# A change to a kernel

A Trainium2 kernel in Tile for eight cores. Each change is traced through the code before it is run; then its result is given, and at the end why.

## The inputs

From the reference program:

~~~python
D_MODEL = 1024
BATCH = 1
SEQ = 512
DEPTH = 2
CHUNK = 64
HEAD_DIM = 64
QBLOCK = 128
ROPE_THETA = 10000.0
EPS = 1e-6
NEG = -1e30
A_HEADS = 8
IDX_HEADS = 4
IDX_DIM = 64
IDX_TOPK_MAX = 256
B_HEADS = 8
B_PAST_CHUNKS = 8
B_REL_CLIP = 256
C_HEADS = 8
D_HEADS = 8
D_KV_HEADS = 2
D_GROUP = D_HEADS // D_KV_HEADS
D_WINDOW = 128
D_WINDOW_CHUNKS = -(-D_WINDOW // CHUNK)
D_FF = 2816
CONV_WIDTH = 3
N_EVEN = (DEPTH + 1) // 2
N_ODD = DEPTH // 2
EVEN_SPLITS = (A_HEADS * HEAD_DIM, A_HEADS * HEAD_DIM, A_HEADS * HEAD_DIM,
               IDX_HEADS * IDX_DIM, IDX_DIM, IDX_HEADS,
               B_HEADS * HEAD_DIM, B_HEADS * HEAD_DIM, B_HEADS * HEAD_DIM)
ODD_SPLITS = (C_HEADS * HEAD_DIM, C_HEADS * HEAD_DIM, C_HEADS * HEAD_DIM, C_HEADS,
              D_HEADS * HEAD_DIM, D_KV_HEADS * HEAD_DIM, D_KV_HEADS * HEAD_DIM)
EVEN_IN = sum(EVEN_SPLITS)
ODD_IN = sum(ODD_SPLITS)
EVEN_OUT = (A_HEADS + B_HEADS) * HEAD_DIM
_drawn_inputs = setup_float32
def setup_float32(seed: int = 0) -> dict:
    key = jax.random.key(0)
    ks = jax.random.split(key, 17)
    f32 = jnp.float32
    nrm = lambda k, shape, s: jax.random.normal(k, shape, f32) * s
    return {
        'x': nrm(ks[0], (BATCH, SEQ, D_MODEL), 1.0),
        'norm_mix_g': 1.0 + nrm(ks[1], (DEPTH, D_MODEL), 0.1),
        'norm_ffn_g': 1.0 + nrm(ks[2], (DEPTH, D_MODEL), 0.1),
        'norm_out_g': 1.0 + nrm(ks[3], (D_MODEL,), 0.1),
        'even_w_in': nrm(ks[4], (N_EVEN, D_MODEL, EVEN_IN), D_MODEL ** -0.5),
        'even_w_out': nrm(ks[5], (N_EVEN, EVEN_OUT, D_MODEL), EVEN_OUT ** -0.5),
        'idx_k_ln_g': 1.0 + nrm(ks[6], (N_EVEN, IDX_DIM), 0.1),
        'idx_k_ln_b': nrm(ks[7], (N_EVEN, IDX_DIM), 0.02),
        'rel_bias': nrm(ks[8], (N_EVEN, B_HEADS, 2 * B_REL_CLIP + 1), 0.5),
        'odd_w_in': nrm(ks[9], (N_ODD, D_MODEL, ODD_IN), D_MODEL ** -0.5),
        'odd_w_out': nrm(ks[10], (N_ODD, ODD_OUT, D_MODEL), ODD_OUT ** -0.5),
        'forget_b': jax.random.uniform(ks[11], (N_ODD, C_HEADS), f32, 1.0, 5.0),
        'sinks': nrm(ks[12], (N_ODD, D_HEADS), 1.0),
        'ffn_w_up': nrm(ks[13], (DEPTH, D_MODEL, 2 * D_FF), D_MODEL ** -0.5),
        'ffn_conv_w': nrm(ks[14], (DEPTH, CONV_WIDTH, 2 * D_FF), CONV_WIDTH ** -0.5),
        'ffn_conv_b': nrm(ks[15], (DEPTH, 2 * D_FF), 0.02),
        'ffn_w_down': nrm(ks[16], (DEPTH, D_FF, D_MODEL), D_FF ** -0.5),
    }
def setup_float32(seed=0):
    import zlib
    import numpy as np
    out = dict(_drawn_inputs(seed))
    spreads = {}
    factors = {'idx_k_ln_b': 4.264, 'sinks': 8.0}
    for name, (base, spread) in spreads.items():
        noise = np.random.default_rng([zlib.crc32(name.encode()), seed]).standard_normal(out[name].shape)
        drawn = base * np.exp(spread * noise) if base else spread * noise
        out[name] = jnp.asarray(drawn.astype(out[name].dtype))
    for name, factor in factors.items():
        out[name] = (out[name] * factor).astype(out[name].dtype)
    return out
def setup_inputs():
    return {k: jnp.asarray(v).astype(jnp.bfloat16) for k, v in setup_float32(0).items()}
~~~

## The kernel

This version passes the check below. Parts that the changes do not touch are left out, as marked.

~~~python
import numpy as np
import ml_dtypes
from concourse import mybir, bass
BF = mybir.dt.bfloat16
F32 = mybir.dt.float32
AF = mybir.ActivationFunctionType
ALU = mybir.AluOpType
AX = mybir.AxisListType
RG = [list(range(8))]
NEG = -1e30
EPS = 1e-6
FP = 118
STAG = 5
WAIT0 = 6
WAIT1 = 2
MASKWAIT = 1
PE_G = True
PE_U = True
def input_shard_spec():
    c = ("core_a", "core_b", "hbm")
    return {
        "norm_ffn_g": (None, c),
        "even_w_out": (None, None, c),
        "odd_w_out": (None, None, c),
        "ffn_w_down": (None, None, c),
        "forget_b": (None, c),
        "sinks": (None, c),
        "rel_bias": (None, c, None),
    }
def _tables():
    inv = 1.0 / (10000.0 ** (np.arange(0, 64, 2, dtype=np.float32) / 64))
    ang = np.arange(512, dtype=np.float32)[:, None] * inv[None, :]
    c, s = np.cos(ang), np.sin(ang)
    return np.concatenate([c, c, -s, s], axis=1).astype(np.float32)
def kernel(tc, ins, outs):
    nc = tc.nc
# ... lines 37 to 42 left out
    p = np.arange(128)
    ident_np = np.eye(128, dtype=np.float32)
    tri_np = (p[:, None] <= p[None, :]).astype(np.float32)
    causal_np = np.where(p[None, :] <= p[:, None], 0.0, NEG).astype(np.float32)
# ... lines 47 to 56 left out
    with (
        tc.sbuf_pool(name="wt", bufs=1) as wt,
        tc.sbuf_pool(name="gx", bufs=1) as gx,
        tc.sbuf_pool(name="wk", bufs=2) as wk,
        tc.sbuf_pool(name="sm", bufs=4) as sm,
        tc.psum_pool(name="psum", bufs=8) as psp,
        tc.tile_pool(name="dr", bufs=1, space=bass.MemoryType.DRAM) as dr,
    ):
        maskG = gx.tile([128, 3, 512], BF, name="maskG")
        yG = [gx.tile([128, 8, 128], BF, name=f"yG{b}") for b in range(4)]
        Gx = [[gx.tile([128, 8, 65], F32, name=f"G{b}{i}") for i in range(2)] for b in range(4)]
        aG = [gx.tile([128, 8, 3, 128], BF, name=f"aG{b}") for b in range(4)]
        allg = [maskG[:]] + [t[:] for t in yG] + [t[:] for g in Gx for t in g] + [t[0:FP] for t in aG]
        with tc.collective(replica_groups=RG, shared_outs=allg, sems=33) as cc:
            body(locals())
def body(v):
    tc, nc, ins, out, pid, cc = (v[k] for k in ("tc", "nc", "ins", "out", "pid", "cc"))
    wt, wk, sm, psp, dr = (v[k] for k in ("wt", "wk", "sm", "psp", "dr"))
    maskG, yG, Gx, aG = (v[k] for k in ("maskG", "yG", "Gx", "aG"))
    rope_d, adm_d, cbf_d, tri_d, ropeb_d = (v[k] for k in ("rope_d", "adm_d", "cbf_d", "tri_d", "ropeb_d"))
    dma = nc.sync.dma_start
    nsem = [0]
    def gather(dst, src, pattern, **sizes):
        s = cc.sems[nsem[0]]
        nsem[0] += 1
        inc = cc.remote_dma_broadcast_einops(dst, src, remote_sem=s, repeat=pattern, sizes=sizes or None)
        cc.wait_inc(s, inc, acquire=[dst])
    ixc = tc.sbuf_pool(name="ix", bufs=1)
    ix = ixc.__enter__()
    xpc = tc.sbuf_pool(name="xp", bufs=1)
    xp = xpc.__enter__()
    xt = xp.tile([128, 4, 1024], BF, name="xt")
    cbf = wt.tile([128, 896], BF, name="cbf")
    gv = wt.tile([12, 128], BF, name="gv")
# ... lines 91 to 99 left out
    rdram = dr.tile([1, 768], BF, name="rdram")
    adma(out=rdram[0:1, 0:513], in_=ins["rel_bias"][0])
    adma(out=rdram[0:1, 513:768].rearrange("o (i u) -> o i u", u=1), in_=bass.AP(ins["rel_bias"], 512, [[513, 1], [0, 255], [1, 1]]))
    wi0 = ix.tile([128, 8, 324], BF, name="wi0")
    dma(out=wi0[:], in_=ins["even_w_in"][0][:, 1536:1860].rearrange("(a p) d -> p a d", p=128))
    lnr = ix.tile([128, 2, 64], BF, name="lnr")
# ... lines 106 to 108 left out
    tC = ix.tile(B4, F32, name="tC")
    tD = ix.tile(B4, F32, name="tD")
    rope = ix.tile([128, 4, 128], F32, name="rope")
    dma(out=rope[:], in_=rope_d[:, :].rearrange("(b p) d -> p b d", p=128))
    ropeq = ix.tile([48, 128], F32, name="ropeq")
    adm = ix.tile([128, 256], BF, name="adm")
    nc.gpsimd.memset(adm[:], 0.0)
    gvo = wt.tile([4, 128], BF, name="gvo")
    dma(out=gvo[0:1, :], in_=ins["norm_mix_g"][1:2, bass.ds(pid * 128, 128)])
# ... lines 118 to 122 left out
    win = [wt.tile([128, 8, 384], BF, name="win0"), wt.tile([128, 8, 385], BF, name="win1")]
    def load_cols(dst, src, off):
        n = dst.shape[-1]
        dma(out=dst, in_=src[:, bass.ds(off, n)].rearrange("(a p) d -> p a d", p=128))
    ropeb = wt.tile([128, 4, 128], BF, name="ropeb")
    dma(out=ropeb[:], in_=ropeb_d[:, :].rearrange("(b p) d -> p b d", p=128))
    dma(out=cbf[:, 128:896], in_=cbf_d[:, 128:896])
    cv = wt.tile([16, 354], BF, name="cv")
# ... lines 131 to 136 left out
    xo = wt.tile([128, 4, 128], BF, name="xo")
    dma(out=xo[:], in_=ins["x"][0][:, bass.ds(pid * 128, 128)].rearrange("(b p) d -> p b d", p=128))
    toep = wt.tile([128, 512], BF, name="toep")
    dma(out=toep[:], in_=bass.AP(rdram[:].tensor, rdram[:].offset + 129, [[1, 128], [1, 512]]))
    wup, wdn = [None, None], [None, None]
    def load_out(name, t):
        src = ins[name][0]
        dma(out=t[0:64], in_=src[0:512, :].rearrange("(a p) d -> p a d", p=64))
        dma(out=t[64:128], in_=src[512:1024, :].rearrange("(a p) d -> p a d", p=64))
    def load_up(l, pool):
        wup[l] = pool.tile([128, 8, 2, 354], BF, name=f"wup{l}")
        nc.gpsimd.memset(wup[l][:, :, :, 352:354], 0.0)
        for g in range(2):
            dma(out=wup[l][:, :, g, 0:352], in_=ins["ffn_w_up"][l][:, bass.ds(pid * 352 + 2816 * g, 352)].rearrange("(a p) d -> p a d", p=128))
    def load_dn(l, pool):
        wdn[l] = pool.tile([128, 8, 3, 128], BF, name=f"wdn{l}")
        src = ins["ffn_w_down"][l].rearrange("(r f) d -> r f d", r=8)
        for r in range(8):
            dma(out=wdn[l][0:117, r], in_=src[r, 0:351, :].rearrange("(p m) d -> p m d", m=3))
        dma(out=wdn[l][117:118, :, 0, :], in_=src[:, 351:352, :].rearrange("r o d -> o r d"))
    wout = [wt.tile([128, 8, 128], BF, name=f"wout{l}") for l in range(2)]
# ... lines 158 to 165 left out
    fb = wt.tile([128, 1], BF, name="fb")
    dma(out=fb[:], in_=bass.AP(ins["forget_b"], 0, [[0, 128], [1, 1]]))
    sk = wt.tile([1, 1], BF, name="sk")
    dma(out=sk[:], in_=ins["sinks"][:, :])
    tri = wt.tile([128, 128], F32, name="tri")
# ... lines 171 to 174 left out
    onesb = wt.tile([128, 128], BF, name="onesb")
    nc.vector.memset(onesb[:], 1.0)
    mhalf = wt.tile([128, 4], F32, name="mhalf")
    nc.vector.memset(mhalf[:], -0.5)
    onesf = wt.tile([128, 128], F32, name="onesf")
    nc.vector.memset(onesf[:], 1.0)
    tpx = psp.tile([128, 1024], BF, name="tp", tag="ps")
    nc.tensor.transpose(tpx[:, 0:8], gv[0:8, :], cbf[0:8, 0:8])
    gcol = wt.tile([128, 8], F32, name="gcol")
    nc.vector.tensor_scalar(out=gcol[:], in0=tpx[:, 0:8], scalar1=32.0, scalar2=None, op0=ALU.mult)
    G0 = wt.tile([128, 4, 8, 128], BF, name="G0")
    ss0 = wt.tile([128, 4], F32, name="ss0")
    rs0 = wt.tile([128, 4], F32, name="rs0")
    hqa = wt.tile([128, 8, 48], BF, name="hqa")
    for b in range(4):
        tp = psp.tile([128, 1024], BF, name="tp", tag="ps")
# ... lines 191 to 199 left out
    for b in range(4):
        junk = wk.tile([128, 1024], BF, name="ob")
# ... lines 202 to 212 left out
    def rope_ops(eng, dst, x, tab, shape, name, dt):
        A = (xq if dt == F32 else wk).tile([128] + shape, dt, name=name + "A")[:x.shape[0]]
        B = (xq if dt == F32 else wk).tile([128] + shape, dt, name=name + "B")[:x.shape[0]]
        bc = lambda t, n: t.unsqueeze(1).to_broadcast([x.shape[0], shape[0], n])
        eng.tensor_tensor(out=A, in0=x, in1=bc(tab[:, 0:64], 64), op=ALU.mult)
        eng.tensor_tensor(out=B[:, :, 0:32], in0=x[:, :, 32:64], in1=bc(tab[:, 64:96], 32), op=ALU.mult)
        eng.tensor_tensor(out=B[:, :, 32:64], in0=x[:, :, 0:32], in1=bc(tab[:, 96:128], 32), op=ALU.mult)
        eng.tensor_tensor(out=dst, in0=A, in1=B, op=ALU.add)
    def emit_index():
        pki = psp.tile([128, 512], F32, name="pm", tag="ps")
# ... lines 223 to 225 left out
        pq = psp.tile([128, 512], F32, name="pm", tag="ps")
        for a in range(8):
            nc.tensor.matmul(pq[0:48, 0:324], lhsT=hqa[:, a, :], rhs=wi0[:, a, :], start=(a == 0), stop=(a == 7))
        tpc = psp.tile([128, 1024], BF, name="tp", tag="ps")
# ... lines 230 to 232 left out
        ksum = sm.tile([128, 4], F32, name="ksum")
        nc.vector.tensor_reduce(out=ksum[:], in_=pk3, axis=AX.X, op=ALU.add)
        kc = ix.tile(B4, F32, name="kc")
        nc.vector.scalar_tensor_tensor(out=kc[:], in0=ksum[:].unsqueeze(2).to_broadcast(B4), scalar=-1.0 / 64, in1=pk3, op0=ALU.mult, op1=ALU.add)
        ksq = ix.tile(B4, F32, name="ksq")
        kg = ix.tile(B4, F32, name="kg")
# ... lines 239 to 241 left out
        kB = ix.tile(B4, F32, name="kB")
        pool.tensor_tensor(out=kB[:, :, lo], in0=kg[:, :, hi], in1=rope[:, :, 64:96], op=ALU.mult)
        pool.tensor_tensor(out=kB[:, :, hi], in0=kg[:, :, lo], in1=rope[:, :, 96:128], op=ALU.mult)
        kA = ix.tile(B4, F32, name="kA")
        nc.vector.tensor_tensor(out=kA[:], in0=kg[:], in1=rope[:, :, 0:64], op=ALU.mult)
        nc.vector.tensor_scalar(out=ss0[:], in0=ss0[:], scalar1=1024 * EPS, scalar2=None, op0=ALU.add)
        ve = sm.tile([128, 4], F32, name="ve")
        kvar = sm.tile([128, 4], F32, name="kvar")
        nc.vector.tensor_reduce(out=kvar[:], in_=ksq[:], axis=AX.X, op=ALU.add)
        nc.vector.tensor_scalar(out=ve[:], in0=ss0[:], scalar1=EPS, scalar2=None, op0=ALU.mult)
        qib = xq.tile([48, 4, 64], BF, name="qib")
        rqA = xq.tile([48, 4, 64], F32, name="rqA")
        rqB = xq.tile([48, 4, 64], F32, name="rqB")
# ... lines 255 to 257 left out
        krs = sm.tile([128, 4], F32, name="krs")
# ... lines 259 to 265 left out
        wq = sm.tile([128, 4], F32, name="wq")
        pool.memset(wq[:], 0.0)
        kib = xq.tile(B4, BF, name="kib")
# ... lines 269 to 272 left out
        tpq = psp.tile([128, 1024], BF, name="tp", tag="ps")
        for i in range(4):
            nc.tensor.transpose(tpq[0:64, 48 * i:48 * i + 48], qib[:, i], cbf[0:48, 0:48])
        tpk = psp.tile([128, 1024], BF, name="tp", tag="ps")
        for b in range(4):
            nc.tensor.transpose(tpk[0:64, 128 * b:128 * b + 128], kib[:, b], ident)
        kiT = xq.tile([64, 512], BF, name="kiT")
        qiT = xq.tile([64, 4, 64], BF, name="qiT")
# ... lines 281 to 284 left out
        sc = xq.tile([128, 256], F32, name="score")
        for h in range(4):
            ps = psp.tile([128, 512], F32, name="pss", tag="ps")
            for u in range(2):
                nc.tensor.matmul(ps[64 * u:64 * u + 64, 0:256], lhsT=qiT[:, h, :], rhs=kiT[:, 256 * u:256 * u + 256], start=True, stop=True)
            rl = xq.tile([128, 256], F32, name="rl", bufs=2)
# ... lines 291 to 293 left out
    def topk(sc, kA):
        scw = xq.tile([128, 256], F32, name="scw")
        tv = xq.tile([128, 128], F32, name="tv")
        for it in range(16):
            src = sc if it == 0 else scw
            t8 = tv[:, 8 * it:8 * it + 8]
            nc.vector.max(out=t8, in_=src[:])
            yield
            if it < 15:
                nc.vector.match_replace(out=scw[:], in_to_replace=t8, in_values=src[:], imm_value=-3e38)
                yield
        hi_v = tv[64:128, :]
        rev = bass.AP(hi_v.tensor, hi_v.offset + 127, [list(hi_v.ap[0]), [-1, 128]])
        mm = xq.tile([64, 128], F32, name="mm")
        nc.vector.tensor_tensor(out=mm[:], in0=tv[0:64, :], in1=rev, op=ALU.max)
        yield
        thr = sm.tile([128, 1], F32, name="thr")
        nc.vector.tensor_reduce(out=thr[0:64], in_=mm[:], axis=AX.X, op=ALU.min)
        yield
        nc.vector.tensor_copy(out=thr[64:128], in_=thr[0:64])
        yield
        gt = kA[:].rearrange("p b d -> p (b d)")
        eq = xq.tile([128, 256], F32, name="eq")
        cg = sm.tile([128, 1], F32, name="cg")
        ce = sm.tile([128, 1], F32, name="ce")
        nc.vector.tensor_scalar(out=gt, in0=sc[:], scalar1=thr[:], scalar2=0.0, op0=ALU.is_gt, op1=ALU.add, accum_out=cg[:])
        nc.vector.tensor_scalar(out=eq[:], in0=sc[:], scalar1=thr[:], scalar2=0.0, op0=ALU.is_equal, op1=ALU.add, accum_out=ce[:])
        off = sm.tile([128, 1], F32, name="off")
        nc.vector.tensor_tensor(out=off[0:64], in0=cg[0:64], in1=cg[64:128], op=ALU.add)
        nc.vector.tensor_scalar(out=gt, in0=gt, scalar1=-NEG, scalar2=NEG, op0=ALU.mult, op1=ALU.add)
        nc.vector.tensor_tensor(out=off[64:128], in0=off[0:64], in1=ce[0:64], op=ALU.add)
        yield
        nc.vector.tensor_tensor_scan(out=scw[:], data0=eq[:], data1=eq[:], initial=off[:], op0=ALU.add, op1=ALU.bypass)
        yield
        nc.vector.scalar_tensor_tensor(out=eq[:], in0=scw[:], scalar=128.0, in1=eq[:], op0=ALU.is_le, op1=ALU.mult)
        yield
        mk = wt.tile([128, 256], BF, name="mk")
        nc.vector.scalar_tensor_tensor(out=mk[:], in0=eq[:], scalar=-NEG, in1=gt, op0=ALU.mult, op1=ALU.add)
        s_ = cc.sems[nsem[0]]
        nsem[0] += 1
        inc = 0
        for h in range(2):
            inc += cc.remote_dma_broadcast_einops(maskG[:, :, 256 * h:256 * h + 256], mk[64 * h:64 * h + 48, :], remote_sem=s_, repeat="R (b j) k -> S (R j) b k", sizes=dict(b=3))
        cc.wait_inc(s_, inc, acquire=[maskG[:]])
    def emit_hres():
        tpx = psp.tile([128, 1024], BF, name="tp", tag="ps")
        for b in range(4):
            nc.tensor.transpose(tpx[:, 128 * b:128 * b + 128], xo[:, b, :], ident)
        nc.tensor.transpose(tpx[:, 512:515], gvo[0:3, :], cbf[0:3, 0:3])
        nc.scalar.copy(out=hres[:], in_=tpx[:, 0:512])
        nc.scalar.activation(out=gown[:], in_=tpx[:, 512:515], func=AF.Copy, scale=32.0)
    hres = wt.tile([128, 512], F32, name="hres")
    gown = wt.tile([128, 3], F32, name="gown")
    cvT = wt.tile([128, 3, 16], F32, name="cvT")
    GS = [g for g, on in ((0, PE_G), (1, PE_U)) if on]
    diag = [wt.tile([128, max(len(GS), 1), 3, 4, FP], BF, name=f"diag{l}") for l in range(2)]
    def build_diag(l, eng):
        for gi, g in enumerate(GS):
            for m in range(3):
                for t in range(4):
                    r = (l * 3 + t) * 2 + g if t < 3 else 12 + 2 * l + g
                    eng.tensor_scalar(out=diag[l][0:FP, gi, m, t, :], in0=ident[0:FP, 0:FP], scalar1=cvT[0:FP, m, r:r + 1], scalar2=1.0, op0=ALU.mult, op1=ALU.mult)
                    yield
    qT = [wt.tile([128, 512], BF, name=f"qT{l}") for l in range(2)]
    kT = [wt.tile([128, 512], BF, name=f"kT{l}") for l in range(2)]
    qkv = [wt.tile([128, 4, 384], BF, name=f"qkv{l}") for l in range(2)]
    hs = [wt.tile([128, 6, 514], BF, name=f"hs{l}") for l in range(2)]
    for l in range(2):
        nc.gpsimd.memset(hs[l][:, :, 0:2], 0.0)
    nlf = wt.tile([128, 4], F32, name="nlf")
    nlfs = wt.tile([128, 4], F32, name="nlfs")
    negF = wt.tile([33, 512], BF, name="negF")
    nc.gpsimd.memset(negF[:], 0.0)
    def mm_in(l, b, G):
        ps = psp.tile([128, 512], F32, name="pm", tag="ps")
        N = 384 + l
        for a in range(8):
            nc.tensor.matmul(ps[:, 0:N], lhsT=G[:, a, 0:128], rhs=win[l][:, a, 0:N], start=(a == 0), stop=(a == 7))
        return ps
    def in_proj(l, b, G, rs):
        ps = mm_in(l, b, G)
        yield
        yield from pace(5)
        if l == 1:
            z = sm.tile([128, 1], F32, name="z")
            nc.vector.scalar_tensor_tensor(out=z[:], in0=ps[:, 384:385], scalar=rs, in1=fb[:], op0=ALU.mult, op1=ALU.add)
        nc.scalar.activation(out=qkv[l][:, b, :], in_=ps[:, 0:384], func=AF.Copy, scale=rs)
        yield
        if l == 1:
            mz = sm.tile([128, 1], F32, name="mz")
            nc.vector.tensor_scalar(out=mz[:], in0=z[:], scalar1=0.0, scalar2=None, op0=ALU.min)
            az = sm.tile([128, 1], F32, name="az")
            nc.scalar.activation(out=az[:], in_=z[:], func=AF.Abs)
            u = sm.tile([128, 1], F32, name="u")
            nc.scalar.activation(out=u[:], in_=az[:], func=AF.Exp, scale=-1.0)
            ln = sm.tile([128, 1], F32, name="ln")
            nc.scalar.activation(out=ln[:], in_=u[:], func=AF.Ln, bias=1.0)
        x = qkv[l][:, b, 0:256].rearrange("p (s h d) -> p s h d", s=2, h=2)[:, :, l, :]
        rope_ops(nc.vector if l else nc.gpsimd, x, x, ropeb[:, b, :], [2, 64], "rp", BF)
        yield
        if l == 0:
            yield from pace(2)
        tp = psp.tile([128, 1024], BF, name="tp", tag="ps")
        nc.tensor.transpose(tp[:, 0:128], qkv[l][:, b, 0:128], ident)
        nc.tensor.transpose(tp[:, 128:256], qkv[l][:, b, 128:256], ident)
        yield
        if l == 0:
            nc.scalar.activation(out=qT[l][:, 128 * b:128 * b + 128], in_=tp[:, 0:128], func=AF.Copy, scale=0.125)
        else:
            nc.vector.tensor_scalar(out=qT[l][:, 128 * b:128 * b + 128], in0=tp[:, 0:128], scalar1=0.125, scalar2=None, op0=ALU.mult)
        nc.scalar.copy(out=kT[l][:, 128 * b:128 * b + 128], in_=tp[:, 128:256])
        if l == 1:
            nc.vector.tensor_tensor(out=nlf[:, b:b + 1], in0=ln[:], in1=mz[:], op=ALU.subtract)
            yield
            pf = psp.tile([128, 512], F32, name="pa", tag="ps")
            if b:
                nc.tensor.matmul(pf[0:1, 0:128], lhsT=nlfs[:, b - 1:b], rhs=onesf[:], start=True, stop=False)
            nc.tensor.matmul(pf[0:1, 0:128], lhsT=nlf[:, b:b + 1], rhs=tri[:], start=(b == 0), stop=True)
            if b == 0:
                nc.vector.tensor_copy(out=nlfs[:, 0:1], in_=nlf[:, 0:1])
            else:
                nc.vector.tensor_tensor(out=nlfs[:, b:b + 1], in0=nlfs[:, b - 1:b], in1=nlf[:, b:b + 1], op=ALU.add)
            yield
            cols = slice(128 * b, 128 * b + 128)
            nc.vector.tensor_copy(out=negF[0:1, cols], in_=pf[0:1, 0:128])
            nc.vector.tensor_tensor(out=negF[32:33, cols], in0=pf[0:1, 0:128], in1=negF[0:1, cols], op=ALU.subtract)
        yield
    def scores(l, b, hd):
        s = psp.tile([128, 512], F32, name="pss", tag="ps")
        p0 = 64 * hd
        n = 128 * (b + 1)
        nx, k0 = n, 0
        qs = qT[l][p0:p0 + 64, 128 * b:128 * b + 128]
        if l == 0 and hd == 0:
            msk = chunkm if b == 0 else maskG[:, b - 1, 0:n]
            nc.tensor.matmul(s[:, 0:n], lhsT=qs, rhs=kT[l][p0:p0 + 64, 0:n], start=True, stop=False)
            nc.tensor.matmul(s[:, 0:n], lhsT=ident, rhs=msk, start=False, stop=True)
        elif l == 0:
            nc.tensor.matmul(s[:, 0:n], lhsT=qs, rhs=kT[l][p0:p0 + 64, 0:n], start=True, stop=False)
            for c in range(b + 1):
                d = b - c
                nc.tensor.matmul(s[:, 128 * c:128 * c + 128], lhsT=toep[:, 128 * d:128 * d + 128], rhs=anti, start=False, stop=(c == b))
        elif hd == 0:
            nc.tensor.matmul(s[:, 0:n], lhsT=qs, rhs=kT[l][p0:p0 + 64, 0:n], start=True, stop=False)
            nc.tensor.matmul(s[:, n - 128:n], lhsT=ident, rhs=causal, start=False, stop=False)
            nc.tensor.matmul(s[:, 0:n], lhsT=onesb[0:33, :], rhs=negF[:, 0:n], start=False, stop=True)
        else:
            k0 = max(b - 1, 0)
            n = 128 * (b + 1 - k0)
            nx = n + 1
            nc.tensor.matmul(s[:, 0:n], lhsT=ident, rhs=winm[:, 256 - n:256], start=True, stop=False)
            nc.tensor.matmul(s[:, 0:n], lhsT=qs, rhs=kT[l][p0:p0 + 64, 128 * k0:128 * k0 + n], start=False, stop=False)
            nc.tensor.matmul(s[:, n:n + 1], lhsT=onesb[0:1, :], rhs=sk[:], start=False, stop=True)
        return s, n, nx, k0
    def attend(l, b, heads, y, act_scale=False):
        sc = []
        for hd in heads:
            sc.append(scores(l, b, hd))
            yield
        Ps = []
        rsum = sm.tile([128, 2], F32, name="rsum", bufs=8)
        for i, (s, n, nx, k0) in enumerate(sc):
            mx = sm.tile([128, 1], F32, name="mx")
            nc.vector.tensor_reduce(out=mx[:], in_=s[:, 0:nx], axis=AX.X, op=ALU.max, negate=True)
            P = wk.tile([128, 520], BF, name="P", bufs=3)
            nc.scalar.activation(out=P[:, 0:nx], in_=s[:, 0:nx], func=AF.Exp, bias=mx[:], accum_out=rsum[:, i:i + 1])
            Ps.append(P)
            yield
        yield
        tp = psp.tile([128, 1024], BF, name="tp", tag="ps")
        PT = wk.tile([128, 1024], BF, name="PT", bufs=3)
        c0 = 0
        for i, (s, n, nx, k0) in enumerate(sc):
            for k in range(n // 128):
                nc.tensor.transpose(tp[:, c0 + 128 * k:c0 + 128 * k + 128], Ps[i][:, 128 * k:128 * k + 128], ident)
            c0 += n
        yield
        nc.scalar.copy(out=PT[:, 0:c0], in_=tp[:, 0:c0])
        ri = sm.tile([128, 2], F32, name="ri")
        nc.vector.reciprocal(out=ri[:, 0:len(heads)], in_=rsum[:, 0:len(heads)])
        yield
        o = psp.tile([128, 512], F32, name="pa", tag="ps")
        c0 = 0
        for i, (s, n, nx, k0) in enumerate(sc):
            hd, nb = heads[i], n // 128
            for k in range(nb):
                nc.tensor.matmul(o[:, 64 * i:64 * i + 64], lhsT=PT[:, c0 + 128 * k:c0 + 128 * k + 128], rhs=qkv[l][:, k0 + k, 256 + 64 * hd:320 + 64 * hd], start=(k == 0), stop=(k == nb - 1))
            c0 += n
        yield
        for i, hd in enumerate(heads):
            if act_scale:
                nc.scalar.activation(out=y[:, 64 * hd:64 * hd + 64], in_=o[:, 64 * i:64 * i + 64], func=AF.Copy, scale=ri[:, i:i + 1])
            else:
                nc.vector.tensor_scalar(out=y[:, 64 * hd:64 * hd + 64], in0=o[:, 64 * i:64 * i + 64], scalar1=ri[:, i:i + 1], scalar2=None, op0=ALU.mult)
        yield
    def send_y(b, y):
        tp = psp.tile([128, 1024], BF, name="tp", tag="ps")
        nc.tensor.transpose(tp[:, 0:128], y[:], ident)
        yield
        ym = wk.tile([128, 128], BF, name="ym")
        nc.scalar.copy(out=ym[:], in_=tp[:, 0:128])
        gather(yG[b][:], ym[:], "R p f -> S p R f")
        for _ in range(WAIT[0]):
            yield
    def send_h(b, gc, G):
        msg = wk.tile([128, 65], F32, name="msg")
        h = hres[:, 128 * b:128 * b + 128]
        sq = wk.tile([128, 128], BF, name="sq")
        nc.scalar.activation(out=sq[:], in_=h, func=AF.Square)
        nc.vector.tensor_scalar(out=msg[:, 0:64].bitcast(BF), in0=h, scalar1=gc, scalar2=None, op0=ALU.mult)
        yield
        ps = psp.tile([128, 512], F32, name="pa", tag="ps")
        nc.tensor.matmul(ps[:, 0:1], lhsT=sq[:], rhs=onesb[:, 0:1], start=True, stop=True)
        yield
        nc.vector.tensor_scalar(out=msg[:, 64:65], in0=ps[:, 0:1], scalar1=128 * EPS, scalar2=None, op0=ALU.add)
        gather(G[:], msg[:], "R p f -> S p R f")
        for _ in range(WAIT[0]):
            yield
    def out_proj(l, b):
        o = psp.tile([128, 512], F32, name="pa", tag="ps")
        for a in range(8):
            nc.tensor.matmul(o[:, 0:128], lhsT=wout[l][:, a, :], rhs=yG[b][:, a, :], start=(a == 0), stop=(a == 7))
        yield
        hb = hres[:, 128 * b:128 * b + 128]
        nc.vector.tensor_tensor(out=hb, in0=o[:, 0:128], in1=hb, op=ALU.add)
    def rstd(G):
        ss = sm.tile([128, 1], F32, name="ss")
        nc.vector.tensor_reduce(out=ss[:], in_=G[:, :, 64:65].rearrange("p a b -> p (a b)"), axis=AX.X, op=ALU.add)
        r = sm.tile([128, 1], F32, name="rstd", bufs=8)
        nc.gpsimd.tensor_tensor(out=r[:], in0=ss[:], in1=mhalf[:, 0:1], op=ALU.pow)
        return r[:]
    def ffn(l, b, Gf):
        G = Gf[:].bitcast(BF)
        c0 = 2 + 128 * b
        def up(g):
            ps = psp.tile([128, 512], F32, name="pm", tag="ps")
            for m in range(3):
                for a in range(8):
                    nc.tensor.matmul(ps[0:FP, 128 * m:128 * m + 128], lhsT=wup[l][:, a, g, m:354:3], rhs=G[:, a, 0:128], start=(a == 0), stop=(a == 7))
            return ps
        def evac(g, ps):
            nc.vector.tensor_tensor(out=hs[l][0:FP, 3 * g:3 * g + 3, c0:c0 + 128], in0=ps[0:FP, 0:384].rearrange("p (w f) -> p w f", w=3),
                                    in1=rb[0:FP].unsqueeze(1).to_broadcast([FP, 3, 128]), op=ALU.mult)
        def conv(g):
            cp = psp.tile([128, 512], F32, name="pm", tag="ps")
            for m in range(3):
                ccv = cp[0:FP, 128 * m:128 * m + 128]
                for t in (3, 0, 1, 2):
                    src = onesb[0:FP, :] if t == 3 else hs[l][0:FP, 3 * g + m, 128 * b + t:128 * b + t + 128]
                    nc.tensor.matmul(ccv, lhsT=diag[l][0:FP, GS.index(g), m, t, :], rhs=src, start=(t == 3), stop=(t == 2))
            return cp
        while lock[0] not in (None, b):
            yield
        lock[0] = b
        def tap(g, m, t):
            r = (l * 3 + t) * 2 + g
            return hs[l][0:FP, 3 * g + m, 128 * b + t:128 * b + t + 128], cvT[0:FP, m, r:r + 1]
        def conv_vec(g):
            cp = wk.tile([128, 384], F32, name=f"cp{g}")
            for m in range(3):
                src, w = tap(g, m, 2)
                nc.scalar.activation(out=cp[0:FP, 128 * m:128 * m + 128], in_=src, func=AF.Identity, scale=w, bias=cvT[0:FP, m, 12 + 2 * l + g:13 + 2 * l + g])
            yield
            for m in range(3):
                for t in (1, 0):
                    src, w = tap(g, m, t)
                    cs = cp[0:FP, 128 * m:128 * m + 128]
                    nc.vector.scalar_tensor_tensor(out=cs, in0=src, scalar=w, in1=cs, op0=ALU.mult, op1=ALU.add)
            return cp
        rs = rstd(Gf)
        p0 = up(0)
        yield
        dgr = wk.tile([128, 128], BF, name="dgr")
        nc.vector.tensor_scalar(out=dgr[:], in0=ident, scalar1=rs, scalar2=None, op0=ALU.mult)
        rp = psp.tile([128, 512], F32, name="pa", tag="ps")
        nc.tensor.matmul(rp[:, 0:128], lhsT=onesb[:], rhs=dgr[:], start=True, stop=True)
        p1 = up(1)
        rb = wk.tile([128, 128], F32, name="rb")
# ... lines 572 to 574 left out
        if PE_G:
            evac(1, p1)
            cg = conv(0)
        else:
            cg = yield from conv_vec(0)
            evac(1, p1)
        yield
        th = wk.tile([128, 384], BF, name="th")
        nc.scalar.activation(out=th[0:FP], in_=cg[0:FP, 0:384], func=AF.Tanh, scale=0.5)
        if PE_U:
            cu = conv(1)
        else:
            cu = yield from conv_vec(1)
        yield
        a1 = wk.tile([128, 384], BF, name="a1")
        nc.vector.scalar_tensor_tensor(out=a1[0:FP], in0=th[0:FP], scalar=1.0, in1=cg[0:FP, 0:384], op0=ALU.add, op1=ALU.mult)
        yield
        act = wk.tile([128, 3, 128], BF, name="act")
        nc.vector.tensor_tensor(out=act[0:FP].rearrange("p m f -> p (m f)"), in0=a1[0:FP], in1=cu[0:FP, 0:384], op=ALU.mult)
        lock[0] = None
        gather(aG[b][0:FP], act[0:FP], "R p m f -> S p R m f")
        for _ in range(WAIT[0] + 1):
            yield
    KT = [(r, m, FP if m == 0 else FP - 1) for r in range(8) for m in range(3)]
    def down(l, b):
        o = psp.tile([128, 512], F32, name="pa", tag="ps")
        for i, (r, m, K) in enumerate(KT):
            nc.tensor.matmul(o[:, 0:128], lhsT=wdn[l][0:K, r, m, :], rhs=aG[b][0:K, r, m, :], start=(i == 0), stop=(i == 23))
        yield
        hb = hres[:, 128 * b:128 * b + 128]
        nc.vector.scalar_tensor_tensor(out=hb, in0=o[:, 0:128], scalar=0.5, in1=hb, op0=ALU.mult, op1=ALU.add)
    def final(b, hbf):
        o = psp.tile([128, 512], F32, name="pa", tag="ps")
        nc.tensor.matmul(o[:, 0:128], lhsT=hbf, rhs=ident2, start=True, stop=False)
        for i, (r, m, K) in enumerate(KT):
            nc.tensor.matmul(o[:, 0:128], lhsT=aG[b][0:K, r, m, :], rhs=wdn[1][0:K, r, m, :], start=False, stop=(i == 23))
        yield
        msg = wk.tile([128, 65], F32, name="msg")
        junk = wk.tile([128, 128], BF, name="sq")
        s1 = sm.tile([128, 1], F32, name="s1")
        nc.scalar.activation(out=junk[:], in_=o[:, 0:128], func=AF.Square, scale=0.5, accum_out=s1[:])
        nc.vector.tensor_scalar(out=msg[:, 0:64].bitcast(BF), in0=o[:, 0:128], scalar1=0.5, scalar2=None, op0=ALU.mult)
        yield
        nc.vector.tensor_scalar(out=msg[:, 64:65], in0=s1[:], scalar1=128 * EPS, scalar2=None, op0=ALU.add)
        G = Gx[b][1]
        gather(G[:], msg[:], "R p f -> S p R f")
        for _ in range(WAIT[0]):
            yield
        r = rstd(G)
        yield
        ob = wk.tile([128, 1024], BF, name="ob")
        nc.vector.scalar_tensor_tensor(out=ob[:].rearrange("p (a f) -> p a f", a=8), in0=G[:].bitcast(BF)[:, :, 0:128], scalar=r, in1=gout[:].rearrange("p (a f) -> p a f", a=8), op0=ALU.mult, op1=ALU.mult)
        dma(out=out[0][128 * b:128 * b + 128, :], in_=ob[:])
    lock = [None]
    WAIT = [WAIT0]
    early = [True]
    def pace(n):
        for _ in range(n):
            if not early[0]:
                return
            yield
    hbf = wt.tile([128, 4, 128], BF, name="hbf")
    ys = {}
    def pre(b):
        yield from in_proj(0, b, G0[:, b], rs0[:, b:b + 1])
        ys[b] = wk.tile([128, 128], BF, name="y", bufs=4)
        yield from attend(0, b, (1,), ys[b], True)
    def main(b):
        yield from attend(0, b, (0,), ys[b], b == 0)
        yield from send_y(b, ys[b])
        yield from out_proj(0, b)
        yield from send_h(b, gown[:, 1:2], Gx[b][0])
        yield from ffn(0, b, Gx[b][0])
        yield from down(0, b)
        yield from send_h(b, gown[:, 0:1], Gx[b][1])
        r = rstd(Gx[b][1])
        yield from in_proj(1, b, Gx[b][1][:].bitcast(BF), r)
        y = wk.tile([128, 128], BF, name="y", bufs=4)
        yield from attend(1, b, (1, 0), y)
        yield from send_y(b, y)
        yield from out_proj(1, b)
        nc.scalar.copy(out=hbf[:, b, :], in_=hres[:, 128 * b:128 * b + 128])
        yield from send_h(b, gown[:, 2:3], Gx[b][0])
        yield from ffn(1, b, Gx[b][0])
        yield from final(b, hbf[:, b, :])
    def chain(*gs):
        for g in gs:
            yield from g
    def delay(n):
        for _ in range(n):
            yield
    live = []
    def rounds(n=None, until=None):
        k = 0
        while live and (n is None or k < n):
            for g in list(live):
                try:
                    next(g)
                except StopIteration:
                    live.remove(g)
                    if g is until:
                        return
            k += 1
    E = mybir.EngineType
    with tc.manual_schedule(engines={E.PE, E.DVE, E.Activation, E.Pool}):
        sc, kA = emit_index()
        for _ in build_diag(0, nc.gpsimd):
            pass
        emit_hres()
        nc.gpsimd.memset(toep[0:64, 0:64], NEG)
        tk = topk(sc, kA)
        live += [tk, chain(pre(0), main(0)), chain(delay(5), pre(1)), chain(delay(9), pre(2)), chain(delay(13), pre(3)),
                 chain(delay(20), build_diag(1, nc.gpsimd))]
        rounds(until=tk)
        WAIT[0] = WAIT1
        early[0] = False
        xqc.__exit__(None, None, None)
        ixc.__exit__(None, None, None)
        latec = tc.sbuf_pool(name="late", bufs=1)
        late = latec.__enter__()
        gout = late.tile([128, 1024], BF, name="gout")
        dma(out=gout[:], in_=bass.AP(ins["norm_out_g"], 0, [[0, 128], [1, 1024]]))
        nc.vector.tensor_scalar(out=gout[:], in0=gout[:], scalar1=32.0, scalar2=None, op0=ALU.mult)
        rounds(MASKWAIT)
        for b in range(1, 4):
            live.append(main(b))
            rounds(STAG if b < 3 else None)
        latec.__exit__(None, None, None)
~~~

## The check

Each version is built for the chip and then run in the instruction-level simulator with its race detector on. The run must end, and the outputs must be finite and agree with the reference within bounds. A version can fail by a data race, a semaphore race, a deadlock, NaN or inf, wrong values, a read of memory that it has not written, or a refusal by the build. The simulator fills memory that was never written with NaN and refuses most reads of bytes that still belong to an earlier tile. Tile gives a tile its slot at its first write; tiles of one tag take their slots in the order in which the code first writes them, while other ready work may be reordered; a deadlock over slots is found when the kernel is built.

## Change 1, to the kernel above

~~~diff
--- before.py
+++ after.py
@@ -10,10 +10,8 @@
 NEG = -1e30
 EPS = 1e-6
 FP = 118
-STAG = 5
-WAIT0 = 6
-WAIT1 = 2
-MASKWAIT = 1
+MSG_LAT = 2.2
+ACT_LAT = 4.0
 PE_G = True
 PE_U = True
 def input_shard_spec():
@@ -69,11 +67,83 @@
         allg = [maskG[:]] + [t[:] for t in yG] + [t[:] for g in Gx for t in g] + [t[0:FP] for t in aG]
         with tc.collective(replica_groups=RG, shared_outs=allg, sems=33) as cc:
             body(locals())
+class Engine:
+    def __init__(self, real, key, log):
+        self._real, self._key, self._log = real, key, log
+    def __getattr__(self, name):
+        call = getattr(self._real, name)
+        if not callable(call) or name == "dma_start":
+            return call
+        def wrapped(*args, **kw):
+            out = kw.get("out", args[0] if args else None)
+            cols = 1
+            src = kw.get("in_", kw.get("in0"))
+            for ap in (out, src):
+                c = 1
+                for d in getattr(ap, "shape", (1,))[1:]:
+                    c *= int(d)
+                cols = max(cols, c)
+            if self._key == "PE":
+                w = kw.get("lhsT", args[2] if len(args) > 2 else None)
+                c = 1
+                for d in out.shape[1:]:
+                    c *= int(d)
+                cost = 0.00055 * max(c, 48) * (4 if getattr(w, "dtype", BF) == F32 else 1)
+            elif self._key == "ACT":
+                cost = 0.1 + 0.00078 * cols + 0.09 * ("accum_out" in kw)
+                if kw.get("func") == AF.Ln:
+                    cost += 2.6
+            elif self._key == "DVE":
+                cost = 0.062 + 0.00104 * cols
+            else:
+                cost = 0.5 if kw.get("op") == ALU.pow else 0.12 + 0.002 * cols
+            self._log.append((self._key, cost))
+            return call(*args, **kw)
+        return wrapped
+class Core:
+    def __init__(self, nc, log):
+        self._nc = nc
+        self.tensor = Engine(nc.tensor, "PE", log)
+        self.scalar = Engine(nc.scalar, "ACT", log)
+        self.vector = Engine(nc.vector, "DVE", log)
+        self.gpsimd = Engine(nc.gpsimd, "POOL", log)
+    def __getattr__(self, name):
+        return getattr(self._nc, name)
+class Plan:
+    HOP = {"PE": 0.2, "ACT": 0.18, "DVE": 0.13, "POOL": 0.15}
+    def __init__(self, log):
+        self.log, self.free, self.live = log, dict.fromkeys(self.HOP, 0.0), []
+    def add(self, gen, ready=0.0):
+        self.live.append([ready, len(self.live), gen])
+    def run(self, until=None):
+        while self.live:
+            item = min(self.live, key=lambda x: (x[0], x[1]))
+            del self.log[:]
+            try:
+                extra = next(item[2]) or 0.0
+                done = False
+            except StopIteration:
+                extra, done = 0.0, True
+            t, last = item[0], None
+            for key, cost in self.log:
+                if last not in (None, key):
+                    t += self.HOP[last]
+                t = max(t, self.free[key]) + cost
+                self.free[key], last = t, key
+            if last is not None:
+                t += self.HOP[last]
+            item[0] = t + extra
+            if done:
+                self.live = [x for x in self.live if x is not item]
+                if item[2] is until:
+                    return t
 def body(v):
     tc, nc, ins, out, pid, cc = (v[k] for k in ("tc", "nc", "ins", "out", "pid", "cc"))
     wt, wk, sm, psp, dr = (v[k] for k in ("wt", "wk", "sm", "psp", "dr"))
     maskG, yG, Gx, aG = (v[k] for k in ("maskG", "yG", "Gx", "aG"))
     rope_d, adm_d, cbf_d, tri_d, ropeb_d = (v[k] for k in ("rope_d", "adm_d", "cbf_d", "tri_d", "ropeb_d"))
+    log = []
+    nc = Core(nc, log)
     dma = nc.sync.dma_start
     nsem = [0]
     def gather(dst, src, pattern, **sizes):
@@ -373,7 +443,6 @@
     def in_proj(l, b, G, rs):
         ps = mm_in(l, b, G)
         yield
-        yield from pace(5)
         if l == 1:
             z = sm.tile([128, 1], F32, name="z")
             nc.vector.scalar_tensor_tensor(out=z[:], in0=ps[:, 384:385], scalar=rs, in1=fb[:], op0=ALU.mult, op1=ALU.add)
@@ -391,8 +460,6 @@
         x = qkv[l][:, b, 0:256].rearrange("p (s h d) -> p s h d", s=2, h=2)[:, :, l, :]
         rope_ops(nc.vector if l else nc.gpsimd, x, x, ropeb[:, b, :], [2, 64], "rp", BF)
         yield
-        if l == 0:
-            yield from pace(2)
         tp = psp.tile([128, 1024], BF, name="tp", tag="ps")
         nc.tensor.transpose(tp[:, 0:128], qkv[l][:, b, 0:128], ident)
         nc.tensor.transpose(tp[:, 128:256], qkv[l][:, b, 128:256], ident)
@@ -455,13 +522,13 @@
         for i, (s, n, nx, k0) in enumerate(sc):
             mx = sm.tile([128, 1], F32, name="mx")
             nc.vector.tensor_reduce(out=mx[:], in_=s[:, 0:nx], axis=AX.X, op=ALU.max, negate=True)
-            P = wk.tile([128, 520], BF, name="P", bufs=3)
+            P = wk.tile([128, 520], BF, name="P", bufs=6)
             nc.scalar.activation(out=P[:, 0:nx], in_=s[:, 0:nx], func=AF.Exp, bias=mx[:], accum_out=rsum[:, i:i + 1])
             Ps.append(P)
             yield
         yield
         tp = psp.tile([128, 1024], BF, name="tp", tag="ps")
-        PT = wk.tile([128, 1024], BF, name="PT", bufs=3)
+        PT = wk.tile([128, 1024], BF, name="PT", bufs=4)
         c0 = 0
         for i, (s, n, nx, k0) in enumerate(sc):
             for k in range(n // 128):
@@ -490,15 +557,14 @@
         tp = psp.tile([128, 1024], BF, name="tp", tag="ps")
         nc.tensor.transpose(tp[:, 0:128], y[:], ident)
         yield
-        ym = wk.tile([128, 128], BF, name="ym")
+        ym = wk.tile([128, 128], BF, name="ym", bufs=4)
         nc.scalar.copy(out=ym[:], in_=tp[:, 0:128])
         gather(yG[b][:], ym[:], "R p f -> S p R f")
-        for _ in range(WAIT[0]):
-            yield
+        yield MSG_LAT
     def send_h(b, gc, G):
-        msg = wk.tile([128, 65], F32, name="msg")
+        msg = wk.tile([128, 65], F32, name="msg", bufs=4)
         h = hres[:, 128 * b:128 * b + 128]
-        sq = wk.tile([128, 128], BF, name="sq")
+        sq = wk.tile([128, 128], BF, name="sq", bufs=4)
         nc.scalar.activation(out=sq[:], in_=h, func=AF.Square)
         nc.vector.tensor_scalar(out=msg[:, 0:64].bitcast(BF), in0=h, scalar1=gc, scalar2=None, op0=ALU.mult)
         yield
@@ -507,8 +573,7 @@
         yield
         nc.vector.tensor_scalar(out=msg[:, 64:65], in0=ps[:, 0:1], scalar1=128 * EPS, scalar2=None, op0=ALU.add)
         gather(G[:], msg[:], "R p f -> S p R f")
-        for _ in range(WAIT[0]):
-            yield
+        yield MSG_LAT
     def out_proj(l, b):
         o = psp.tile([128, 512], F32, name="pa", tag="ps")
         for a in range(8):
@@ -543,7 +608,7 @@
                     nc.tensor.matmul(ccv, lhsT=diag[l][0:FP, GS.index(g), m, t, :], rhs=src, start=(t == 3), stop=(t == 2))
             return cp
         while lock[0] not in (None, b):
-            yield
+            yield 0.3
         lock[0] = b
         def tap(g, m, t):
             r = (l * 3 + t) * 2 + g
@@ -593,8 +658,7 @@
         nc.vector.tensor_tensor(out=act[0:FP].rearrange("p m f -> p (m f)"), in0=a1[0:FP], in1=cu[0:FP, 0:384], op=ALU.mult)
         lock[0] = None
         gather(aG[b][0:FP], act[0:FP], "R p m f -> S p R m f")
-        for _ in range(WAIT[0] + 1):
-            yield
+        yield ACT_LAT
     KT = [(r, m, FP if m == 0 else FP - 1) for r in range(8) for m in range(3)]
     def down(l, b):
         o = psp.tile([128, 512], F32, name="pa", tag="ps")
@@ -609,8 +673,8 @@
         for i, (r, m, K) in enumerate(KT):
             nc.tensor.matmul(o[:, 0:128], lhsT=aG[b][0:K, r, m, :], rhs=wdn[1][0:K, r, m, :], start=False, stop=(i == 23))
         yield
-        msg = wk.tile([128, 65], F32, name="msg")
-        junk = wk.tile([128, 128], BF, name="sq")
+        msg = wk.tile([128, 65], F32, name="msg", bufs=4)
+        junk = wk.tile([128, 128], BF, name="sq", bufs=4)
         s1 = sm.tile([128, 1], F32, name="s1")
         nc.scalar.activation(out=junk[:], in_=o[:, 0:128], func=AF.Square, scale=0.5, accum_out=s1[:])
         nc.vector.tensor_scalar(out=msg[:, 0:64].bitcast(BF), in0=o[:, 0:128], scalar1=0.5, scalar2=None, op0=ALU.mult)
@@ -618,21 +682,13 @@
         nc.vector.tensor_scalar(out=msg[:, 64:65], in0=s1[:], scalar1=128 * EPS, scalar2=None, op0=ALU.add)
         G = Gx[b][1]
         gather(G[:], msg[:], "R p f -> S p R f")
-        for _ in range(WAIT[0]):
-            yield
+        yield MSG_LAT
         r = rstd(G)
         yield
         ob = wk.tile([128, 1024], BF, name="ob")
         nc.vector.scalar_tensor_tensor(out=ob[:].rearrange("p (a f) -> p a f", a=8), in0=G[:].bitcast(BF)[:, :, 0:128], scalar=r, in1=gout[:].rearrange("p (a f) -> p a f", a=8), op0=ALU.mult, op1=ALU.mult)
         dma(out=out[0][128 * b:128 * b + 128, :], in_=ob[:])
     lock = [None]
-    WAIT = [WAIT0]
-    early = [True]
-    def pace(n):
-        for _ in range(n):
-            if not early[0]:
-                return
-            yield
     hbf = wt.tile([128, 4, 128], BF, name="hbf")
     ys = {}
     def pre(b):
@@ -660,21 +716,6 @@
     def chain(*gs):
         for g in gs:
             yield from g
-    def delay(n):
-        for _ in range(n):
-            yield
-    live = []
-    def rounds(n=None, until=None):
-        k = 0
-        while live and (n is None or k < n):
-            for g in list(live):
-                try:
-                    next(g)
-                except StopIteration:
-                    live.remove(g)
-                    if g is until:
-                        return
-            k += 1
     E = mybir.EngineType
     with tc.manual_schedule(engines={E.PE, E.DVE, E.Activation, E.Pool}):
         sc, kA = emit_index()
@@ -683,20 +724,21 @@
         emit_hres()
         nc.gpsimd.memset(toep[0:64, 0:64], NEG)
         tk = topk(sc, kA)
-        live += [tk, chain(pre(0), main(0)), chain(delay(5), pre(1)), chain(delay(9), pre(2)), chain(delay(13), pre(3)),
-                 chain(delay(20), build_diag(1, nc.gpsimd))]
-        rounds(until=tk)
-        WAIT[0] = WAIT1
-        early[0] = False
+        plan = Plan(log)
+        plan.add(tk)
+        plan.add(chain(pre(0), main(0)), 0.3)
+        for b in range(1, 4):
+            plan.add(pre(b), 0.3 + 0.5 * b)
+        plan.add(build_diag(1, nc.gpsimd), 8.0)
+        t = plan.run(until=tk)
         xqc.__exit__(None, None, None)
         ixc.__exit__(None, None, None)
         latec = tc.sbuf_pool(name="late", bufs=1)
         late = latec.__enter__()
         gout = late.tile([128, 1024], BF, name="gout")
         dma(out=gout[:], in_=bass.AP(ins["norm_out_g"], 0, [[0, 128], [1, 1024]]))
-        nc.vector.tensor_scalar(out=gout[:], in0=gout[:], scalar1=32.0, scalar2=None, op0=ALU.mult)
-        rounds(MASKWAIT)
+        nc.gpsimd.tensor_scalar(out=gout[:], in0=gout[:], scalar1=32.0, scalar2=1.0, op0=ALU.mult, op1=ALU.mult)
         for b in range(1, 4):
-            live.append(main(b))
-            rounds(STAG if b < 3 else None)
+            plan.add(main(b), t + MSG_LAT + 0.01 * b)
+        plan.run()
         latec.__exit__(None, None, None)
~~~

### Trace

1. Hunks, in order.
 - Constants: `STAG`, `WAIT0`, `WAIT1`, `MASKWAIT` go; `MSG_LAT`, `ACT_LAT` come.
 - New `Engine`, `Core`, `Plan`: pass-through wrappers that log costs, and a chooser of the next generator.
 - `nc = Core(nc, log)` inside `body`.
 - `pace` calls leave `in_proj`.
 - `attend`: tag `P` 3 to 6 slots, `PT` 3 to 4.
 - `send_y`, `send_h`, `final`: `ym`, `msg`, `sq` 2 to 4 slots; counted yields become `yield MSG_LAT`.
 - `ffn`: the lock poll yields 0.3; the tail yields `ACT_LAT`.
 - `WAIT`, `early`, `pace`, `delay`, `rounds` go.
 - The driver adds generators to `plan`, runs until `tk`, then adds `main(1..3)`; `gout` scaling moves to Pool with two operations.

2. Do the wrappers change an instruction? `wrapped` computes a cost, then `return call(*args, **kw)` passes everything on. `transpose(tp, in, ident)` takes `out` from `args[0]`, and `matmul(ps, lhsT=...)` the same. `memset(ap, 0.0)` has no `in_`; `getattr(None, "shape", (1,))` gives one column. `dma_start` comes back unwrapped, and `nc.sync` goes through `Core.__getattr__`. The printed calls survive the wrapping.

3. Does `Plan.run` terminate? `next(item[2]) or 0.0` accepts a bare yield or a float. `min` compares only `(ready, index)`, so a duplicated index after a removal merely ties. `until=tk` is met by identity and returns `t`. A lock poll logs nothing, so its item moves by 0.3 and the holder becomes the minimum again. The Python loop ends.

4. Semaphores. Each `gather` takes the next of 33. Per block: two `yG`, three `send_h`, one in `final`, two `aG`, which is 8; four blocks give 32, and the mask one more. Total 33, each used once. The order depends only on the cost table, identical on all cores, so the numbering agrees.

5. Can `main(b)` read `ys[b]` before `pre(b)` sets it? A `pre` matmul step costs 8 × 384 × 0.00055 = 1.69, so the four occupy PE until about 7.1. Evacuation, rope on Pool (about 1.25) and transposes put `ys[3]` near 10. `topk` has 31 scan steps of at least 0.33 + 0.13, over 14 before its tail, and `main(b)` starts 2.2 later. The dictionary is filled by then.

6. Layer 0 keys: `scores(0, 3, 1)` reads `kT[0][..., 0:512]`. The four `pre` generators leave their matmul step about 1.7 apart, in order 0, 1, 2, 3, and pass the same stages. Block 3 reaches its scores after the `kT` copies of blocks 0 to 2 have been issued.

7. Slots. `PT`, `ym`, `msg`, `sq` and `y` hold at most one tile per block, so four fit. `P` may hold two per block in layer 1; six slots cover three blocks inside that stage at once. PSUM: polling blocks hold none, one-head attention holds one score tile, `ffn` three at its peak (`p0`, `rp`, `p1`), and only one `ffn` holds the lock. Eight slots cover the early phase. Added SBUF is 3120 + 2048 + 512 + 520 + 512 = 6712 bytes before padding; the full total cannot be formed from the printed lines.

8. `gout` on Pool: BF16 in SBUF in place, two immediates, no PSUM operand. The load reuses space released by `ix`; the last `topk` reads come earlier in code. No later Pool operation feeds that load, so Pool only waits.

9. Order between blocks in `ffn`. `evac` writes `hs[l]` columns `c0 = 2 + 128 * b` to `c0 + 127`. `conv` reads `128 * b + t` to `128 * b + t + 127`. For b = 3, t = 0 the first column is 384. Block 2 writes 258 to 385. So `conv` of block 3 needs columns 384 and 385 from block 2, and nothing but code order supplies them: the memset covers only `[:, :, 0:2]`. Does the new order guarantee block 2 first?

10. The removed code spaced the blocks with `rounds(STAG)` and walked `live` in insertion order, so among pollers the lower block came first. Now `plan.add(main(b), t + MSG_LAT + 0.01 * b)` starts blocks 1, 2, 3 almost together. `while lock[0] not in (None, b)` names no block order.

11. Rough run of the model. Before `ffn`, a block needs attention, two messages of 2.2, `out_proj` and `send_h`, about 11. Blocks 1, 2, 3 arrive in order, perhaps half a unit apart through sharing of PE. Block 1 takes the lock. Its `up` is 24 × 128 × 0.00055 = 1.69, twice; two `conv` of 0.85; two `evac` and two products near 0.46 each; the hold is 7 or more. Blocks 2 and 3 poll every 0.3 for all of it.

12. On release, the next poll in model time takes the lock. Block 2's earlier arrival gives it no advantage after many polls: only the phases modulo 0.3 decide. `main(0)` may also poll for `ffn(1, 0)`, which does not order 2 against 3. Nothing printed fixes the phases, since they depend on sums of costs that include unseen lines.

13. If block 3 wins, `conv(0)` issues matmuls whose `rhs` includes `hs[0]` columns 384 and 385, never written. Tile orders accesses by code, so the later `evac` of block 2 becomes a write after read, not a producer. Those bytes hold the NaN fill. Layer 1 would follow: `in_proj(1, 3)` reads `nlfs[:, 2:3]` before block 2 writes it.

14. Layer 1 when layer 0 kept its order: `ffn(0, b)` runs leave blocks about 7 apart, and `ffn(1, b)` comes over 20 later, so waiters of that layer rarely meet. `diag[1]`, started at 8.0 with 24 steps near 0.5, is written before its use.

15. Weighing. Wrappers, semaphores, slots and the Pool operation close on printed lines. The open fault is the unordered lock handoff, with blocks 2 and 3 as the sharpest case; it is deterministic, but about even on these lines. The forecast is a read of unwritten `hs` columns, with a real chance that the poll phases fall in block order.

Verdict before the run: it reads memory that it has not written, or goes out of bounds (chance of passing: 42 in 100).

### Result

The version was refused by the build.

~~~text
ValueError: Not enough space for pool "xp" with 8 kb per partition, max_allocated=0 in MemoryType.SB. There was 5 kb per partition left
Pool allocated at kernel.py:186
~~~

## Why change 1 failed

Another version passed the same check. Against the failing version (the hunks that bear on the fault; 4 others are left out):

~~~diff
--- before.py
+++ after.py
@@ -427,9 +427,8 @@
     qT = [wt.tile([128, 512], BF, name=f"qT{l}") for l in range(2)]
     kT = [wt.tile([128, 512], BF, name=f"kT{l}") for l in range(2)]
     qkv = [wt.tile([128, 4, 384], BF, name=f"qkv{l}") for l in range(2)]
-    hs = [wt.tile([128, 6, 514], BF, name=f"hs{l}") for l in range(2)]
-    for l in range(2):
-        nc.gpsimd.memset(hs[l][:, :, 0:2], 0.0)
+    hs = {}
+    gone = set()
     nlf = wt.tile([128, 4], F32, name="nlf")
     nlfs = wt.tile([128, 4], F32, name="nlfs")
     negF = wt.tile([33, 512], BF, name="negF")
@@ -522,13 +524,13 @@
         for i, (s, n, nx, k0) in enumerate(sc):
             mx = sm.tile([128, 1], F32, name="mx")
             nc.vector.tensor_reduce(out=mx[:], in_=s[:, 0:nx], axis=AX.X, op=ALU.max, negate=True)
-            P = wk.tile([128, 520], BF, name="P", bufs=6)
+            P = wk.tile([128, 520], BF, name="P", bufs=5)
             nc.scalar.activation(out=P[:, 0:nx], in_=s[:, 0:nx], func=AF.Exp, bias=mx[:], accum_out=rsum[:, i:i + 1])
             Ps.append(P)
             yield
         yield
         tp = psp.tile([128, 1024], BF, name="tp", tag="ps")
-        PT = wk.tile([128, 1024], BF, name="PT", bufs=4)
+        PT = wk.tile([128, 1024], BF, name="PT", bufs=3)
         c0 = 0
         for i, (s, n, nx, k0) in enumerate(sc):
             for k in range(n // 128):
@@ -597,22 +598,27 @@
                     nc.tensor.matmul(ps[0:FP, 128 * m:128 * m + 128], lhsT=wup[l][:, a, g, m:354:3], rhs=G[:, a, 0:128], start=(a == 0), stop=(a == 7))
             return ps
         def evac(g, ps):
-            nc.vector.tensor_tensor(out=hs[l][0:FP, 3 * g:3 * g + 3, c0:c0 + 128], in0=ps[0:FP, 0:384].rearrange("p (w f) -> p w f", w=3),
+            nc.vector.tensor_tensor(out=hs[l, b][0:FP, 3 * g:3 * g + 3, 2:130], in0=ps[0:FP, 0:384].rearrange("p (w f) -> p w f", w=3),
                                     in1=rb[0:FP].unsqueeze(1).to_broadcast([FP, 3, 128]), op=ALU.mult)
         def conv(g):
             cp = psp.tile([128, 512], F32, name="pm", tag="ps")
             for m in range(3):
                 ccv = cp[0:FP, 128 * m:128 * m + 128]
                 for t in (3, 0, 1, 2):
-                    src = onesb[0:FP, :] if t == 3 else hs[l][0:FP, 3 * g + m, 128 * b + t:128 * b + t + 128]
+                    src = onesb[0:FP, :] if t == 3 else hs[l, b][0:FP, 3 * g + m, t:t + 128]
                     nc.tensor.matmul(ccv, lhsT=diag[l][0:FP, GS.index(g), m, t, :], rhs=src, start=(t == 3), stop=(t == 2))
             return cp
-        while lock[0] not in (None, b):
+        while lock[0] not in (None, b) or (b and ("ffn", l, b - 1) not in gone):
             yield 0.3
         lock[0] = b
+        hs[l, b] = wk.tile([128, 6, 130], BF, name=f"hs{l}")
+        if b:
+            nc.gpsimd.tensor_copy(out=hs[l, b][0:FP, :, 0:2], in_=hs[l, b - 1][0:FP, :, 128:130])
+        else:
+            nc.gpsimd.memset(hs[l, b][:, :, 0:2], 0.0)
         def tap(g, m, t):
             r = (l * 3 + t) * 2 + g
-            return hs[l][0:FP, 3 * g + m, 128 * b + t:128 * b + t + 128], cvT[0:FP, m, r:r + 1]
+            return hs[l, b][0:FP, 3 * g + m, t:t + 128], cvT[0:FP, m, r:r + 1]
         def conv_vec(g):
             cp = wk.tile([128, 384], F32, name=f"cp{g}")
             for m in range(3):
~~~

The message gives the rule: a pool must fit in the SBUF left beside the pools already open. `xt` is `[128, 4, 1024]` BF, 8192 bytes, which is the 8 kb asked for `xp`; about 5 kb was left.

`wk` is opened before `xp` and reserves every slot of its tags, although `P` or `PT` is first written long after `xt`. The change adds to `wk`, per partition:
- `P`, three slots of 1040 before padding: 3120 bytes
- `PT`, one slot: 2048
- `ym`, two of 256: 512
- `msg`, two of 260 before padding: 520
- `sq`, two of 256: 512

That is 6712 bytes before padding. Without them about 11.5 kb would have been left, and `xp` fits. With them it lacks about 3 kb.

The repair removes two `hs` tiles of 6 × 514 × 2 = 6168 bytes from `wt` (12336). It puts `wk.tile([128, 6, 130], ...)` in their place: two tags of two slots of 1560 bytes before padding, 6240. That frees 6096 before padding. `bufs=5` for `P` frees 1040 before padding, and `bufs=3` for `PT` frees 2048. In all 9184 bytes come back, more than was added, so the shortage is cured and not masked. The halo copy of columns `128:130` keeps the two carried columns that the short tiles would otherwise lose.

On a chip. The build refuses this version, so no program exists and nothing reaches a chip.

The trace in hindsight. Step 7 had the right 6712 bytes before padding and then stopped at "the full total cannot be formed from the printed lines". The trace did not try the sum, and step 15 was then wrong to count the slots among the points that close on printed lines. `wup` and `wdn` outlive `ix`, `xp` and `xq`, and `late` shows only `gout`, so they sit in a pool that stays open from before `ix`; they are counted here under `wt`, since the calls that name the pool are left out. The printed tiles then give, before padding:
- `gx`: 52480
- the larger `wt` tiles: 106180
- `wk`: 29808
- `ix`: 15680
- `xt`: 8192

The sum is 212340. The Trainium skill's SBUF page gives about 208 KiB usable. Only a few hundred bytes remain for all of `sm`, the small `wt` tiles and every left-out tile.

Steps 9 to 13 named a second fault, the lock handoff without block order; it was not run, since the build stopped first. Calling it the first failure was wrong in rank: a refusal by the build precedes any run. In the original kernel, `STAG` spacing and the list order kept lower blocks first. The passing version lacks the fault, because `("ffn", l, b - 1) not in gone` holds a block back.

To carry over. When a change raises `bufs` on tags of a pool that stays open while a large temporary pool is opened, add up all open pools in bytes against the usable SBUF per partition, placing each tile by how long it must live. A growth of a few KiB in late-used tags can refuse an early pool.
